# A change to a kernel

A Trainium2 kernel in raw Bass. Each change is traced through the code before it is run; then its result is given, and at the end why.

## The inputs

From the reference program:

~~~python
D_MODEL = 1024
BATCH = 1
SEQ = 1024
DEPTH = 1
HEAD_DIM = 64
N_Q_HEADS = 8
N_KV_HEADS = 2
GQ = N_Q_HEADS // N_KV_HEADS
WINDOW = 128
BLOCK = 128
ROPE_THETA = 10000.0
D_A = N_Q_HEADS * HEAD_DIM
D_KV = N_KV_HEADS * HEAD_DIM
CHUNK = 128
N_GROUPS = 4
D_B = D_MODEL // 2
GROUP_W = D_B // N_GROUPS
EPS = 1e-6
NEG = -1e30
SPLIT_SIZES = [D_A, D_KV, D_KV, D_A,
               D_B, D_B, D_B,
               2 * D_MODEL]
SPLIT_IDX = [int(s) for s in np.cumsum(SPLIT_SIZES)[:-1]]
D_IN = int(sum(SPLIT_SIZES))
DEPTH_2 = 2
PLE_DIM = 256
N_MIXERS = 2
GLA_HEADS = 4
GLA_KEY_DIM = D_MODEL // 2
GLA_VAL_DIM = D_MODEL
GLA_DK = GLA_KEY_DIM // GLA_HEADS
GLA_DV = GLA_VAL_DIM // GLA_HEADS
GLA_GATE_RANK = 16
GLA_GATE_NORMALIZER = 16.0
GLA_CHUNK = 64
GLA_IN = 2 * GLA_KEY_DIM + 2 * GLA_VAL_DIM + GLA_GATE_RANK
FOX_HEADS = 16
FOX_WIDTH = D_MODEL
FOX_HD = FOX_WIDTH // FOX_HEADS
FOX_BLOCK = 128
FOX_IN = 4 * FOX_WIDTH + FOX_HEADS
N_GLA = (DEPTH_2 + 1) // 2
def setup_inputs(seed=0):
    out = dict(first_inputs(seed))
    for name, value in second_inputs(seed + 1).items():
        if name != "x":
            out[name + "_2"] = value
    return out
def setup_inputs(seed=0):
    import zlib
    import numpy as np
    out = dict(_drawn_inputs(seed))
    spreads = {}
    factors = {'g_post': 2.891,
     'sinks': 8.0,
     'ln_v_g': 7.106,
     'ln_v_b': 8.0,
     'norm_mixer_2': 2.978,
     'gla_b_a_2': 2.836,
     'gla_o_norm_2': 6.101,
     'fox_q_norm_2': 8.0,
     'fox_k_norm_2': 8.0,
     'ple_norm_2': 8.0,
     'final_norm_2': 2.728}
    for name, (base, spread) in spreads.items():
        noise = np.random.default_rng([zlib.crc32(name.encode()), seed]).standard_normal(out[name].shape)
        drawn = base * np.exp(spread * noise) if base else spread * noise
        out[name] = __import__('jax').numpy.asarray(drawn.astype(out[name].dtype))
    for name, factor in factors.items():
        out[name] = (out[name] * factor).astype(out[name].dtype)
    return out
~~~

## The kernel

This version passes the check below. Parts that the changes do not touch are left out, as marked.

~~~python
from contextlib import ExitStack
import numpy as np
import concourse.bass as bass
from concourse import mybir
F32 = mybir.dt.float32
F32R = mybir.dt.float32r
I32 = mybir.dt.int32
ALU = mybir.AluOpType
ACT = mybir.ActivationFunctionType
AX = mybir.AxisListType
P = 128
D = 1024
S = 1024
KC = D // P
NB = S // P
HALF = 512
# ... lines 17 to 20 left out
GLA_HEADS, GLA_RANK = 4, 16
# ... lines 22 to 24 left out
T_PJ, T_WO, T_LR, T_GLA, T_GO, T_PLE0 = 38, 46, 54, 55, 79, 87
T_F, T_FOX, T_FO, T_PLE1, N_TILES = 95, 96, 128, 136, 144
RAW_SLOTS, W_SLOTS = 2, 4
U_Q, U_K, U_V, U_G, U_VB, U_ZA, U_U, U_ZB = 0, 4, 5, 6, 22, 26, 30, 34
# ... lines 29 to 36 stand in the diff
COL = {}
_at = 0
for _name, _n in _COLS:
    COL[_name] = (_at, _n)
    _at += _n
N_COLS = _at
ROW = {"sinks": (0, 8), "ln_g": (8, 512), "ln_b": (520, 512), "b_s": (1032, 512), "b_a": (1544, 512)}
# ... lines 44 to 47 left out
def build(nc, xT, pT, pos, cols, rows, mats, w_ada, w_tiles, ws_t, w_a2, ple_w, outT):
    ctx = ExitStack()
    base = (nc.sbuf_base + 31) // 32 * 32
    KB = 1024
    def sb(name, shape, at, dt=F32):
        return nc.alloc_sbuf_tensor_at(name, shape, dt, offset=base + int(at * KB))
    def sem(name):
        return ctx.enter_context(nc.semaphore(name))
    AH = sb("AH", [P, KC, S], 0, F32R)
    AL = sb("AL", [P, KC, S], 32, F32R)
    Y = sb("Y", [P, KC, S], 64)
    RAW = sb("RAW", [P, RAW_SLOTS, D], 96)
    WH = sb("WH", [P, W_SLOTS, D], 104, F32R)
    WL = sb("WL", [P, W_SLOTS, D], 120, F32R)
    CC = 136
# ... lines 63 to 71 left out
    GG = sb("GG", [P, KC], CC + 0.625)
    CACT = sb("CACT", [P, KC], CC + 0.65625)
    assert CC + 0.6875 <= 144 and N_COLS * 4 <= 480
    X = sb("X", [P, KC, S], 144)
    SQ = sb("SQ", [P, 2, S], 176)
    SQL = sb("SQL", [P, 2, S], 196)
    TN = sb("TN", [P, 2, S], 184)
    RS = sb("RS", [P, S], 192)
    SPARE = sb("SPARE", [P, 1], 206.25)
    RC = sb("RC", [P, NB], 206.5)
# ... lines 82 to 98 left out
    VSH = sb("VSH", [P, 2, 2, P], 184, F32R)
    VSL = sb("VSL", [P, 2, 2, P], 186, F32R)
    PR = sb("PR", [P, 2, 4, 2 * P], 188)
    PTH = sb("PTH", [P, 2, 4 * P], 196, F32R)
    PTL = sb("PTL", [P, 2, 4 * P], 200, F32R)
    SIG = sb("SIG", [P, 2, S], 80)
    NMAX = sb("NMAX", [P, 2, 4], 204)
    NM = sb("NM", [P, 2, 4], 204.0625)
    DEN = sb("DEN", [P, 2, 4], 204.125)
# ... lines 108 to 114 left out
    VNH = sb("VNH", [P, 2, HALF], 164, F32R)
    VNL = sb("VNL", [P, 2, HALF], 168, F32R)
    WSF = sb("WSF", [P, GROUPS, P], 172)
    WSH = sb("WSH", [P, GROUPS, P], 176, F32R)
    WSL = sb("WSL", [P, GROUPS, P], 178, F32R)
# ... lines 120 to 132 left out
    psG = ctx.enter_context(nc.psum_tensor("psG", [P, 4, HALF], F32))
    psA = ctx.enter_context(nc.psum_tensor("psA", [P, 4, HALF], F32))
    def unit(b):
        return psG[:, 2 * b:2 * b + 2, :].rearrange("p a f -> p (a f)")
    def pair(b):
        return psA[:, 2 * b:2 * b + 2, :].rearrange("p a f -> p (a f)")
    def mat(name):
        return MATS[:, MAT[name], :]
    def col(name, j=0):
        return COLS[:, COL[name][0] + j:COL[name][0] + j + 1]
    consts_loaded = sem("consts_loaded")
    x_part = [sem(f"x_part{i}") for i in range(4)]
    x_loaded = sem("x_loaded")
# ... lines 146 to 149 left out
    w_split = sem("w_split")
    tile_begun = sem("tile_begun")
    psum_full = sem("psum_full")
    a_free = sem("a_free")
    psum_free = sem("psum_free")
    a_high = sem("a_high")
    a_ready = sem("a_ready")
    sq_ready = sem("sq_ready")
# ... lines 158 to 164 stand in the diff
    tn_ready = sem("tn_ready")
    dve_step = sem("dve_step")
    act_step = sem("act_step")
    r_ready = sem("r_ready")
    class Chain:
        def __init__(self, eng, s):
            self.eng, self.sem, self.base, self.it, self.per, self.loc = eng, s, 0, 0, 0, 0
        def link(self, ins):
            ins.then_inc(self.sem, 1)
            self.loc += 1
            self.eng.wait_ge(self.sem, self.it * self.per + (self.base + self.loc))
        def loop(self, it, per):
            self.base, self.loc, self.it, self.per = self.base + self.loc, 0, it, per
        def done(self, n):
# ... lines 179 to 216 left out
    x_upd = sem("x_upd")
# ... lines 218 to 238 left out
        def cut(t, turn, i, first=False):
# ... lines 240 to 251 left out
    def three(out, wh, wl, xh, xl, start, stop):
        first = nc.tensor.matmul(out, wh, xh, start=start, stop=False)
        nc.tensor.matmul(out, wh, xl, start=False, stop=False)
        return first, nc.tensor.matmul(out, wl, xh, start=False, stop=stop)
# ... lines 256 to 262 left out
    def gemm(pe, t, u, slot, b, halves=(0, 1), kw=range(KC), ka=range(KC), begun=1, fill=None, free=True, release=False):
        if 0 in halves:
            pe.wait_ge(w_split, t + 1)
            if free:
                pe.wait_ge(psum_free, u - 1)
        mark = Begin(begun)
        def part(h, w, a, first, last):
            ws = slice(w * P, (w + 1) * P)
            xs = slice(h * HALF, (h + 1) * HALF)
            f, l = three(psG[:, 2 * b + h, :], WH[:, slot, ws], WL[:, slot, ws], AH[:, a, xs], AL[:, a, xs], first, last)
            mark.mark(f)
            return l
        kk = list(zip(kw, ka))
        if fill is None and not release:
            for h in halves:
                for n, (w, a) in enumerate(kk):
                    l = part(h, w, a, n == 0, n == len(kk) - 1)
        else:
            for n, (w, a) in enumerate(kk):
                if fill is not None:
                    pe.wait_ge(a_ready, KC * fill + a + 1)
                for h in halves:
                    l = part(h, w, a, n == 0, n == len(kk) - 1)
                if release and n < KC - 1:
                    l.then_inc(a_free, 1)
        if 1 in halves:
            l.then_inc(psum_full, 1)
    def gemm_slices(pe, t, u, slot, b, fill=None, begins=0, free=True):
        mark = Begin(1)
        order = [(h, c) for h in range(2) for c in range(KC)] if fill is None else [(h, c) for c in range(KC) for h in range(2)]
        def cut(h, c):
# ... lines 294 to 299 left out
            ws, xs = slice(c * P, (c + 1) * P), slice(h * HALF, (h + 1) * HALF)
# ... lines 301 to 303 left out
            if (h, c) == order[-1]:
                l.then_inc(psum_full, 1)
        for h, c in order:
            yield lambda h=h, c=c: cut(h, c)
    LAG = 4
    def side_by_side(first, second, fill, free=True):
        one = list(gemm_slices(nc.tensor, *first, fill, 0, free))
        two = list(gemm_slices(nc.tensor, *second, fill, 2 * (KC - LAG), free))
        for n in range(KC + LAG):
            behind = n - LAG
# ... lines 314 to 330 stand in the diff
    def pe_recip(pe, k):
        pe.wait_ge(rc_ready, k + 1)
        for n in range(NB):
            l = nc.tensor.transpose(psA[:, n // 4, (n % 4) * P:(n % 4 + 1) * P], RC[:, n:n + 1].to_broadcast([P, P]), mat("ident"))
        l.then_inc(rs_full, 1)
# ... lines 336 to 338 left out
    def pe_ada_direct(pe, i):
        if i == 0:
            pe.wait_ge(rc_ready, 1)
# ... lines 342 to 351 left out
            l = nc.tensor.matmul(ada_out(i)[0][:, n:n + 1], ASUM[i][:, n * P:(n + 1) * P], mat("ones")[:, 0:1], start=True, stop=True)
# ... lines 353 to 369 left out
            l = nc.tensor.transpose(psA[:, n // 4, (n % 4) * P:(n % 4 + 1) * P], M2[:, n * P:(n + 1) * P], mat("ident"))
        l.then_inc(v_turned, 1)
    def pe_swa(pe):
        def body(it, first, last=False):
            for i in range(4):
# ... lines 375 to 398 left out
                        l = nc.tensor.transpose(psA[:, 2 + hf, j * P:(j + 1) * P], PR[:, i % 2, j, hf * P:(hf + 1) * P], mat("ident"))
# ... lines 400 to 402 left out
                else:
                    pe_tokens(pe, T_VB, U_VB, [2, 3], 1, (0,))
                pe.wait_ge(pt_ready, u + 1)
                for hf in range(2):
                    _, l = three(psA[:, 2, :], VSH[:, i // 2, hf, :], VSL[:, i // 2, hf, :], PTH[:, hf, :], PTL[:, hf, :], hf == 0, hf == 1)
                l.then_inc(o_full, 1)
        gemm(pe, T_G, U_G, T_G % 4, 0, halves=(0,))
        body(0, True)
# ... lines 411 to 427 stand in the diff
                    for c in range(KC):
                        blk, ws = slice(n * P, (n + 1) * P), slice(c * P, (c + 1) * P)
                        wh, wl = WH[:, side, ws], WL[:, side, ws]
                        f, l = three(psG[:, 2 * b + h, s * width:(s + 1) * width], AH[:, c, blk], AL[:, c, blk], wh, wl, c == 0, c == KC - 1)
                        mark.mark(f)
            l.then_inc(psum_full, 1)
    def pe_sgu(pe):
        pe_tokens(pe, T_VB, U_VB, [2, 3], 0, (1,))
# ... lines 436 to 440 left out
    def pe_spatial(pe, j):
        if j == 0:
            pe.wait_ge(ws_ready, 1)
        for n in (2 * j, 2 * j + 1):
# ... lines 445 to 447 left out
            for g in range(GROUPS):
                gs = slice(g * P, (g + 1) * P)
                _, l = three(psA[:, n % 2, gs], VNH[:, n % 2, gs], VNL[:, n % 2, gs], WSH[:, g, :], WSL[:, g, :], True, True)
# ... lines 451 to 460 left out
        def tile(j, i, fill=None):
# ... lines 462 to 466 left out
    def pe_out(pe, t0, u0, fill, begun=0, release=False):
        for j in range(begun, KC):
            gemm(pe, t0 + j, u0 + j, (t0 + j) % 4, (u0 + j) % 2, fill=fill if j == 0 else None, release=release and j == KC - 1)
    def act_table(f):
        nc.scalar.activation(SPARE[:, :], mat("ones")[:, 0:1], f)
    def act_fill(act, f, src, ready, j, shift=None):
        act.wait_ge(ready[0], ready[1])
        if shift is None:
            nc.scalar.activation(AH[:, j, :], src, ACT.Copy).then_inc(a_high, 1)
        else:
# ... lines 477 to 499 stand in the diff
    def act_block1_in(act):
        act.wait_ge(consts_loaded, 48)
        nc.scalar.activation(CACT[:, :], COLS[:, COL["c"][0]:COL["c"][0] + KC], ACT.Silu).then_inc(cact_ready, 1)
        nc.scalar.activation(IDR[:, :], mat("ident"), ACT.Copy).then_inc(r_ready, 1)
        nc.scalar.activation(HIDE[:, :, :], MATS[:, MAT["hide_all"]:MAT["hide_all"] + 3, :], ACT.Copy).then_inc(r_ready, 1)
        for j in range(KC):
            act_squares(act, 0, j, X[:, j, :], (x_part[j // 2], 16))
        act_root(act, 0)
        act.wait_ge(rope_angle, 1)
        nc.scalar.activation(ABSR[:, :], RED[:, :], ACT.Abs).then_inc(act_step, 1)
        act.wait_ge(act_step, 1)
        nc.scalar.activation(COS[:, :], ABSR[:, :], ACT.Sin, bias=col("half_pi"), scale=-1.0).then_inc(rope_ready, 1)
# ... lines 512 to 521 left out
    def act_swa(act):
# ... lines 523 to 532 left out
        def body(it, first, last=False):
            for i in range(4):
# ... lines 535 to 542 left out
                for j in range(4):
                    nc.scalar.activation(PR[:, i % 2, j, :], psA[:, j // 2, (j % 2) * 256:(j % 2 + 1) * 256], ACT.Exp,
                                         bias=NM[:, i % 2, j:j + 1], accum_out=DEN[:, i % 2, j:j + 1])
# ... lines 546 to 572 left out
    def act_sgu(act):
# ... lines 574 to 576 left out
        for name, dst in (("ln_g", LNG[:, :]), ("ln_b", LNB[:, :]), ("b_s", BSB[:, :, :].rearrange("p g f -> p (g f)"))):
            at, n = ROW[name]
# ... lines 579 to 608 left out
    def act_merge(act):
# ... lines 610 to 617 left out
        act_fill(act, 1, Y[:, KC - 1, :], (y_gated, 12), KC - 1)
        with act.Fori(1, 4) as it:
            for b in range(2):
                act.wait_ge(m_ready, it * 2 + (b - 1))
                load(it * 2 + b, b)
        for j in range(KC):
# ... lines 624 to 639 stand in the diff
        dve.wait_ge(consts_loaded, 48)
        link(nc.vector.tensor_scalar(NSINK[:, :], SINK[:, :], -1.0, None, ALU.mult))
        dve.wait_ge(pos_loaded, 16)
        link(nc.vector.tensor_copy(ANG[:, :], POSI[:, :]))
        link(nc.vector.tensor_scalar(ANG[:, :], ANG[:, :], col("inv_freq"), None, ALU.mult))
        magic = 1.5 * 2.0 ** 23
        link(nc.vector.tensor_scalar(TURN[:, :], ANG[:, :], 1.0 / (2 * np.pi), magic, ALU.mult, ALU.add))
        link(nc.vector.tensor_scalar(TURN[:, :], TURN[:, :], -magic, None, ALU.add))
        hi = 6.28125
        mid = float(np.floor((2 * np.pi - hi) * 2 ** 21) / 2 ** 21)
        lo = float(2 * np.pi - hi - mid)
# ... lines 651 to 666 left out
    def dve_ada(dve, i, at):
        dve.wait_ge(ada_done, i + 1)
        b0 = COL["b_ada"][0] + at
# ... lines 670 to 675 left out
    def dve_low(f, j, src):
        nc.vector.wait_ge(a_high, KC * f + j + 1)
        nc.vector.tensor_tensor(AL[:, j, :], src, AH[:, j, :].bitcast(F32), ALU.subtract).then_inc(a_ready, 1)
    def dve_square(dve, k, j):
        dve.wait_ge(sq_ready, KC * k + j + 1)
        if j >= 2:
# ... lines 682 to 690 stand in the diff
        if k:
            dve_rs(dve, k)
        dve.wait_ge(rs_full, k + 1)
        def low(j):
            nc.vector.wait_ge(a_high, KC * f + j + 1)
            if shift is None:
                nc.vector.tensor_tensor(AL[:, j, :], TN[:, j % 2, :], AH[:, j, :].bitcast(F32), ALU.subtract).then_inc(a_ready, 1)
            else:
                nc.vector.scalar_tensor_tensor(AL[:, j, :], TN[:, j % 2, :], shift(j), AH[:, j, :].bitcast(F32),
                                               ALU.add, ALU.subtract).then_inc(a_ready, 1)
        for j in range(KC):
            if j >= 2:
                dve.wait_ge(a_ready, KC * f + j - 1)
            nc.vector.scalar_tensor_tensor(TN[:, j % 2, :], X[:, j, :], gain(j), pair(0), ALU.mult, ALU.mult).then_inc(tn_ready, 1)
            if j:
                dve.wait_ge(tn_ready, KC * n_fill + j)
                low(j - 1)
        dve.wait_ge(tn_ready, KC * n_fill + KC)
        low(KC - 1)
    def dve_rotate(dve, u, scale, dst):
# ... lines 711 to 713 left out
        for q in range(4):
            src, to = slice(32 * q, 32 * q + 32), slice(32 * (q ^ 1), 32 * (q ^ 1) + 32)
# ... lines 716 to 839 left out
    def dve_merge(dve):
        dve.wait_ge(y_gated, 12)
        dve_low(1, KC - 1, Y[:, KC - 1, :])
        def merge(it, b, ahead=0):
# ... lines 844 to 849 left out
            dve.wait_ge(psum_full, j * 2 + (U_PJ + 2))
            nc.vector.tensor_tensor(MB[:, b, :], unit(1), GB[:, b, :], ALU.mult).then_inc(psum_free, 1)
            dve.wait_ge(psum_free, j * 2 + (U_PJ + 2))
            nc.vector.tensor_tensor(Y[:, bass.ds(j, 1), :].rearrange("p a f -> p (a f)"), GA[:, b, :], MB[:, b, :],
                                    ALU.add).then_inc(m_ready, 1)
        with dve.Fori(0, 3) as it:
            for b in range(2):
                merge(it, b)
        merge(3, 0)
        merge(3, 1, KC // 2)
# ... lines 860 to 884 stand in the diff
    GRP = 2 * P
    QIH, QIL = sb("QIH", [P, S], 144, F32R), sb("QIL", [P, S], 148, F32R)
    KIH, KIL = sb("KIH", [P, S], 152, F32R), sb("KIL", [P, S], 156, F32R)
    GVH, GVL = sb("GVH", [P, NB, DV], 160, F32R), sb("GVL", [P, NB, DV], 168, F32R)
    KF = sb("KF", [P, S], 176)
    QF = sb("QF", [P, S], 180)
    DC = sb("DC", [P, S], 184)
    ATL = sb("ATL", [P, S], 184, F32R)
    KTH, KTL = sb("KTH", [P, NB, DK], 188, F32R), sb("KTL", [P, NB, DK], 192, F32R)
# ... lines 894 to 897 left out
    ALR = sb("ALR", [P, S], 207)
    STH, STL = sb("STH", [P, 2, DV], 211, F32R), sb("STL", [P, 2, DV], 213, F32R)
    LAH = sb("LAH", [P, NB, P], 215)
    EX = sb("EX", [P, S], 215)
# ... lines 902 to 906 left out
    PH, PL = sb("PH", [P, 2, S], 64, F32R), sb("PL", [P, 2, S], 72, F32R)
    PWH, PWL = sb("PWH", [P, 2, S], 80, F32R), sb("PWL", [P, 2, S], 88, F32R)
    RSB = sb("RSB", [P, S], 196)
    SG = sb("SG", [P, 2, S], 184)
    parked = sem("parked")
    x_early = sem("x_early")
    x_late = sem("x_late")
    wa_loaded = sem("wa_loaded")
# ... lines 915 to 946 left out
    achain.base = 1
    alink = achain.link
    def gla_units(h):
        first = U_GLA + GLA_UNITS * h
        names = ["k", "v0", "v1"] + (["next_la", "g0", "g1", "next_q"] if h < GLA_HEADS - 1 else ["g0", "g1"])
        u = {n: first + 2 + i for i, n in enumerate(names)}
        u["la"], u["q"] = (gla_units(h - 1)[n] for n in ("next_la", "next_q")) if h else (first, first + 1)
        return u
# ... lines 955 to 957 left out
    GLA_FILL_LAST = [4, 4, 0, 1, 4, 3, 4, 2]
    GLA_FILL_TURN_LAST = {3: 2, 5: 2, 7: 4}
    GLA_BEGUN = 2
# ... lines 961 to 978 stand in the diff
        pe.wait_ge(on_ready, h * 4 + (g + 1))
        for d in range(2):
            for b in range(2):
                at = d * GRP + b * P
                l = nc.tensor.transpose(psA[:, 2 + g % 2, at:at + P], OT[:, b, d * P:(d + 1) * P], mat("ident"))
        l.then_inc(ot_full, 1)
    def pe_gla_head(pe, h):
        u, t = gla_units(h), T_GLA + 6 * h
        more = h + 1 < GLA_HEADS
        pe.wait_ge(psum_free, u["la"] + 1)
        if h:
            pe.wait_ge(st_upd, h * N_ST)
# ... lines 991 to 1000 stand in the diff
        for n in range(NB):
            l = nc.tensor.transpose(psA[:, 2 + n // 4, (n % 4) * P:(n % 4 + 1) * P], KF[:, n * P:(n + 1) * P], mat("ident"))
        l.then_inc(kdt_full, 1)
        pe.wait_ge(qk_ready, h * 2 + 2)
        pe.wait_ge(dc_ready, h + 1)
        for n in range(NB):
            bs = slice(n * P, (n + 1) * P)
            _, l = three(psA[:, n // 4, (n % 4) * P:(n % 4 + 1) * P], KIH[:, bs], KIL[:, bs], QIH[:, bs], QIL[:, bs], True, True)
# ... lines 1009 to 1019 left out
        def fill(n):
            for _ in range(n):
                if queue:
                    queue.pop(0)()
        if not more:
            fill(GLA_AHEAD_LAST)
        def kv(n):
            if n >= 2:
                pe.wait_ge(st_upd, h * N_ST + (n - 1))
            _, l = three(psA[:, n % 2, 0:DV], KTH[:, n, :], KTL[:, n, :], GVH[:, n, :], GVL[:, n, :], True, True)
# ... lines 1030 to 1039 left out
        for n in range(NB):
# ... lines 1041 to 1054 left out
            if n:
                pe.wait_ge(st_ready, h * N_ST + n)
                bs = slice(n * P, (n + 1) * P)
                _, l = three(out(n), QIH[:, bs], QIL[:, bs], STH[:, (n - 1) % 2, :], STL[:, (n - 1) % 2, :], False, n % 2 == 1)
# ... lines 1059 to 1067 left out
    def act_gla_in(act):
        act.wait_ge(x_upd, KC)
        act.dma_start(park, X[:, :, :]).then_inc(parked, 16)
        act.wait_ge(r_ready, 2)
        act.wait_ge(ws_masked, 1)
        act.dma_start(WA2[0:GLA_RANK, :], w_a2).then_inc(wa_loaded, 16)
        at, n = ROW["b_a"]
        act.dma_start(WA2[GLA_RANK:GLA_RANK + 1, :], rows[:, at:at + n]).then_inc(wa_loaded, 16)
    def act_gla(act):
        act.wait_ge(lr_ones, 1)
        act.wait_ge(psum_full, U_LR + 1)
        nc.scalar.activation(ALR[0:GLA_RANK, :], unit(U_LR % 2)[0:GLA_RANK, :], ACT.Copy).then_inc(psum_free, 1)
        act_gla_logits(act, 0)
# ... lines 1081 to 1088 stand in the diff
        u = gla_units(h)
        more = h + 1 < GLA_HEADS
        def buf(x):
            return unit(u[x] % 2)
        act.wait_ge(dc_ready, h + 1)
        nc.scalar.activation(QF[:, :], DC[:, :], ACT.Exp)
        nc.scalar.activation(KF[:, :], DC[:, :], ACT.Exp, scale=-1.0)
        nc.scalar.activation(FE[:, :], FD[:, :], ACT.Exp).then_inc(e_ready, 1)
        act.wait_ge(psum_free, u["q"] + 1)
        nc.scalar.activation(QIH[:, :], QF[:, :], ACT.Copy).then_inc(qh_ready, 1)
        act.wait_ge(psum_free, u["k"] + 1)
        nc.scalar.activation(KIH[:, :], KF[:, :], ACT.Copy).then_inc(kh_ready, 1)
# ... lines 1101 to 1137 left out
    def dve_gla_in(dve):
        nc.vector.memset(ALR[0:GLA_RANK + 1, :], 1.0).then_inc(lr_ones, 1)
    def dve_gla(dve):
        dve.wait_ge(parked, 16)
        dve.wait_ge(a_ready, KC * 4)
        dve_gla_logits(dve, 0)
        for h in range(GLA_HEADS):
            dve_gla_head(dve, h)
    def dve_gla_logits(dve, h):
# ... lines 1147 to 1153 stand in the diff
            dve.wait_ge(psum_free, gla_units(h)["g1"] + 1)
        for d in range(2):
            y = Y[:, 2 * h + d, g * GRP:(g + 1) * GRP]
            l = nc.vector.scalar_tensor_tensor(y, psA[:, 2 + g % 2, d * GRP:(d + 1) * GRP], col("o_gain", d), y, ALU.mult, ALU.mult)
        l.then_inc(og_read, 1)
    def dve_gla_head(dve, h):
        u = gla_units(h)
        more = h + 1 < GLA_HEADS
        def buf(x):
            return unit(u[x] % 2)
        dve.wait_ge(cum_full, h + 1)
        cum = pair(0).rearrange("p (n t) -> p n t", t=P)
        link(nc.vector.tensor_scalar(MID[:, :], cum[:, :, HALF_BLOCK - 1], 1.0, None, ALU.mult))
        link(nc.vector.tensor_tensor(FD[:, :], cum[:, 0:N_ST, P - 1], MID[:, 0:N_ST], ALU.subtract))
        nc.vector.tensor_tensor(FD[:, :], FD[:, :], MID[:, 1:NB], ALU.add)
        nc.vector.tensor_tensor(DC[:, :].rearrange("p (n t) -> p n t", t=P), cum, MID[:, :].unsqueeze(2).to_broadcast([P, NB, P]),
                                ALU.subtract).then_inc(dc_ready, 1)
# ... lines 1171 to 1183 stand in the diff
            dve.wait_ge(vh_ready, h * 2 + (x + 1))
            nc.vector.tensor_tensor(GVL[:, 4 * x:4 * x + 4, :].rearrange("p n f -> p (n f)"), buf(f"v{x}"),
                                    GVH[:, 4 * x:4 * x + 4, :].rearrange("p n f -> p (n f)").bitcast(F32), ALU.subtract).then_inc(psum_free, 1)
        dve.wait_ge(kdth_ready, h + 1)
        nc.vector.tensor_tensor(KTL[:, :, :].rearrange("p n f -> p (n f)"), pair(1),
                                KTH[:, :, :].rearrange("p n f -> p (n f)").bitcast(F32), ALU.subtract).then_inc(kdt_ready, 1)
        dve.wait_ge(at_full, h + 1)
        link(nc.vector.tensor_scalar(ATF[:, :], pair(0), 3e38, -3e38, ALU.min, ALU.max))
        nc.vector.tensor_tensor(ATF[:, :].rearrange("p (n f) -> p n f", f=P), ATF[:, :].rearrange("p (n f) -> p n f", f=P),
                                mat("causal_sum").unsqueeze(1).to_broadcast([P, NB, P]), ALU.mult).then_inc(atf_ready, 1)
# ... lines 1194 to 1197 left out
        def update(n):
            dve.wait_ge(kv_full, h * N_ST + (n + 1))
            new = psA[:, n % 2, 0:DV]
            if n == 0:
                nc.vector.tensor_copy(STF[:, 0, :], new).then_inc(st_upd, 1)
                return
            dve.wait_ge(st_upd, h * N_ST + n)
            if n >= 2:
                dve.wait_ge(st_ready, h * N_ST + (n - 1))
            nc.vector.scalar_tensor_tensor(STF[:, n % 2, :], STF[:, (n - 1) % 2, :], FE[:, n - 1:n], new, ALU.mult, ALU.add).then_inc(st_upd, 1)
        def low(n):
            dve.wait_ge(st_high, h * N_ST + (n + 1))
            nc.vector.scalar_tensor_tensor(STL[:, n % 2, :], STF[:, n % 2, :], FE[:, n:n + 1], STH[:, n % 2, :].bitcast(F32),
                                           ALU.mult, ALU.subtract).then_inc(st_ready, 1)
# ... lines 1212 to 1235 left out
    X_LATE = [slice(7, 8), slice(1, 8, 2)]
# ... lines 1237 to 1240 left out
    def act_mixer_out(act, layer, f, u0, k, y_ready, early):
        for j in range(early, KC):
            act_fill(act, f, Y[:, j, :], y_ready(j), j)
            if j == KC - 1:
                late = X_LATE[layer]
                act.dma_start(X[:, late, :], park[:, late, :]).then_inc(x_late, 16)
        for j in range(KC):
# ... lines 1248 to 1251 left out
            if j in (0, 2):
# ... lines 1253 to 1256 left out
                dst = PWH if j else PH
# ... lines 1258 to 1276 left out
    def dve_mixer_out(dve, layer, f, u0, k, early):
        for j in range(early, KC):
            dve_low(f, j, Y[:, j, :])
        for j in range(KC):
# ... lines 1281 to 1291 left out
            if j in (0, 2):
                n = 2 * layer + j // 2
                high, low = (PWH, PWL) if j else (PH, PL)
# ... lines 1295 to 1300 left out
    def pe_ple(pe, layer, t0, u0, f, k):
        for j in range(KC):
# ... lines 1303 to 1314 left out
            for h in range(2):
                hs = slice(h * HALF, (h + 1) * HALF)
                for c in range(2):
                    _, l = three(psG[:, 2 * b + h, :], PWH[:, c, js], PWL[:, c, js], PH[:, c, hs], PL[:, c, hs], c == 0, c == 1)
# ... lines 1319 to 1339 left out
    def act_root_fill(act, k, n_fill, f, done):
        act_root(act, k)
        act.wait_ge(psum_full, done)
        act_norm_fill(act, k, n_fill, f)
# ... lines 1344 to 1421 left out
        lo = max(n * P, h * HALF)
# ... lines 1423 to 1457 left out
        for cut in v[:4]:
            cut()
        pe_fox_sums(pe, 0, 1)
        for cut in v[4:6]:
# ... lines 1462 to 1468 left out
        for cut in v[6:12]:
            cut()
        pe_fox_spread(pe, 0, 1)
        for cut in v[12:] + gate:
# ... lines 1473 to 1484 left out
        def fill(n, of=queue):
            for _ in range(n):
                if of:
                    of.pop(0)()
# ... lines 1489 to 1545 left out
            l = nc.tensor.transpose(psA[:, n // 4, (n % 4) * P:(n % 4 + 1) * P], VF[:, n * P:(n + 1) * P], mat("ident"))
# ... lines 1547 to 1749 left out
    def dve_fox_pair(dve, p, more):
# ... lines 1751 to 1762 left out
        def low(j):
            r, h, n, lo, w = piece(j)
            dve.wait_ge(ft_high, p * N_P + (j + 1))
            nc.vector.tensor_tensor(FTL[:, j % 2, 0:w], PF[:, j % 2, 0:w], FTH[:, j % 2, 0:w].bitcast(F32), ALU.subtract).then_inc(ft_ready, 1)
# ... lines 1767 to 1838 left out
    def _(sp):
# ... lines 1840 to 1843 left out
    def _(pool):
        pool_stream(pool)
    @block.tensor
    def _(pe):
        pe_block1_in(pe)
        pe_swa(pe)
# ... lines 1850 to 1860 stand in the diff
        pe_sum(pe, 4)
        pe_recip(pe, 4)
        pe_fox(pe)
        pe_out(pe, T_FO, U_FO, 7, FOX_BEGUN, True)
        pe_ple(pe, 1, T_PLE1, U_PLE1, 8, 5)
        pe_sum(pe, 6)
        pe_recip(pe, 6)
    @block.scalar
    def _(act):
        act_block1_in(act)
        act_swa(act)
        act_sgu(act)
# ... lines 1873 to 1882 stand in the diff
        act_fox_in(act)
        act_root_fill(act, 4, 2, 6, U_F)
        act_fox(act)
        act_mixer_out(act, 1, 7, U_FO, 5, lambda j: (fo_read, 4 * (j + 1)), N_FOX_CUT)
        act_ple(act, 1, U_PLE1, 6, 2)
        act_root(act, 6)
    @block.vector
    def _(dve):
        dve_block1_in(dve)
        dve_swa(dve)
        dve_sgu(dve)
# ... lines 1894 to 1901 stand in the diff
        dve_norm_fill(dve, 4, 2, 6, lambda j: col("norm1", j))
        dve_fox(dve)
        dve_mixer_out(dve, 1, 7, U_FO, 5, N_FOX_CUT)
        dve_ple(dve, 1, U_PLE1, 6, 2)
# ... lines 1906 to 1909 left out
def _weight_tiles(x):
# ... lines 1911 to 1913 left out
    at = np.cumsum([0, a, kv, kv, a, HALF, HALF, HALF, 2 * D])
# ... lines 1915 to 1923 left out
    tiles = chunks(paired(q)) + [k, v] + chunks(g) + vb
# ... lines 1925 to 2001 left out
~~~

## The check

Each version is built for the chip and then run in the instruction-level simulator with its race detector on. The run must end, and the outputs must be finite and agree with the reference within bounds. A version can fail by a data race, a semaphore race, a deadlock, NaN or inf, wrong values, a read of memory that it has not written, or a refusal by the build. The simulator fills memory that was never written with NaN and refuses most reads of bytes that still belong to an earlier tile.

## Change 1, to the kernel above

~~~diff
--- before.py
+++ after.py
@@ -29,8 +29,7 @@
 U_PJ, U_WO, U_LR, U_GLA, U_GO, U_PLE0 = 38, 54, 62, 63, 91, 99
 U_F, U_FOX, U_FO, U_PLE1, N_UNITS = 115, 116, 148, 156, 172
 GLA_UNITS = 7
-PE_NORM = 2
-PE_CHUNKS = 4
+SPLIT_NORM = 2
 _COLS = [("g_pre", 8), ("g_post", 8), ("b_ada", 24), ("c", 8), ("norm0", 8), ("norm1", 8), ("ple0", 8),
          ("ple1", 8), ("final", 8), ("o_gain", 2), ("q_gain", 1), ("k_gain", 1), ("b_f", 1),
          ("inv_freq", 1), ("rope_sign", 1), ("eps", 1), ("eps64", 1), ("half_pi", 1)]
@@ -158,7 +157,18 @@
     sq_used = sem("sq_used")
     sum_full = sem("sum_full")
     rms_ready = sem("rms_ready")
-    sq_late = sem("sq_late")
+    wo_full = sem("wo_full")
+    wo_free = sem("wo_free")
+    lo_squares = sem("lo_squares")
+    lo_added = sem("lo_added")
+    lo_sums = sem("lo_sums")
+    lo_root = sem("lo_root")
+    lo_rec = sem("lo_rec")
+    lo_spread = sem("lo_spread")
+    lo_upd = sem("lo_upd")
+    lo_tn = sem("lo_tn")
+    lo_high = sem("lo_high")
+    lo_ready = sem("lo_ready")
     sum_added = sem("sum_added")
     rc_ready = sem("rc_ready")
     rs_full = sem("rs_full")
@@ -314,17 +324,114 @@
             for cut in one[2 * n:2 * n + 2] + (two[2 * behind:2 * behind + 2] if behind >= 0 else []):
                 cut()
     def sq_base(k):
-        return (KC - 1) * k - (KC - 1 - PE_CHUNKS if k > PE_NORM else 0)
+        return (KC - 1) * k + (1 if k > SPLIT_NORM else 0)
     def pe_sums(src, at):
         for n in range(NB):
             l = nc.tensor.matmul(psA[:, 2, at + n:at + n + 1], src[:, n * P:(n + 1) * P], mat("ones")[:, 0:1], start=True, stop=True)
         return l
-    def pe_squares(pe):
-        for j in range(PE_CHUNKS):
-            pe.wait_ge(sq_ready, KC * PE_NORM + j + 1)
-            pe_sums(SQ[:, j % 2, :], NB * j).then_inc(sq_used, 1)
-        pe.wait_ge(sq_late, KC - 1 - PE_CHUNKS)
-        pe_sums(RS, NB * PE_CHUNKS).then_inc(sum_full, 1)
+    LO, HI = slice(0, HALF), slice(HALF, S)
+    WHOLE = KC // 2
+    def pe_half_sums(src, h, at):
+        for n in range(NB // 2):
+            s = (NB // 2 * h + n) * P
+            l = nc.tensor.matmul(psA[:, 2, at + n:at + n + 1], src[:, s:s + P], mat("ones")[:, 0:1], start=True, stop=True)
+            if n < NB // 2 - 1:
+                third = l
+        return third, l
+    def pe_half_spread(h):
+        for n in range(NB // 2):
+            m = NB // 2 * h + n
+            l = nc.tensor.transpose(psA[:, h, n * P:(n + 1) * P], RC[:, m:m + 1].to_broadcast([P, P]), mat("ident"))
+        return l
+    def half_cut(out, slot, c, cols):
+        ws = slice(c * P, (c + 1) * P)
+        return three(out, WH[:, slot, ws], WL[:, slot, ws], AH[:, c, cols], AL[:, c, cols], c == 0, c == KC - 1)
+    def pe_block1_out(pe):
+        for j in range(WHOLE):
+            gemm(pe, T_WO + j, U_WO + j, (T_WO + j) % 4, (U_WO + j) % 2, fill=2 if j == 0 else None)
+        for j in range(WHOLE, KC):
+            pe.wait_ge(w_split, T_WO + j + 1)
+            if j == WHOLE:
+                pe.wait_ge(psum_free, U_WO + WHOLE - 1)
+            elif j == WHOLE + 2:
+                pe.wait_ge(psum_free, U_WO + WHOLE)
+            for c in range(KC):
+                f, l = half_cut(psG[:, j - WHOLE, :], (T_WO + j) % 4, c, LO)
+                if j == WHOLE and c == 0:
+                    f.then_inc(tile_begun, 1)
+            l.then_inc(wo_full, 1)
+        for j in range(WHOLE, KC):
+            pe.wait_ge(wo_free, j - WHOLE + 1)
+            for c in range(KC):
+                f, l = half_cut(psG[:, j - WHOLE, :], (T_WO + j) % 4, c, HI)
+                if j > WHOLE and c == 0:
+                    f.then_inc(tile_begun, 1)
+                if (j, c) == (WHOLE, 2):
+                    pe.wait_ge(lo_added, KC - WHOLE)
+                    pe_half_sums(RS, 0, 0)[1].then_inc(lo_sums, 1)
+                elif (j, c) == (WHOLE, 5):
+                    pe.wait_ge(lo_rec, 1)
+                    pe_half_spread(0).then_inc(lo_spread, 1)
+            l.then_inc(psum_full, 1)
+        pe.wait_ge(lo_added, KC - WHOLE + KC - 1)
+        pe_half_sums(RS, 0, 4)[1].then_inc(lo_sums, 1)
+        pe.wait_ge(lo_rec, 2)
+        pe_half_spread(0).then_inc(lo_spread, 1)
+    def pe_gla_begin(pe):
+        lag, q = 2, T_GLA % 4
+        for n in range(KC + lag):
+            if n < KC:
+                if n == 0:
+                    pe.wait_ge(w_split, T_LR + 1)
+                    pe.wait_ge(psum_free, U_WO + 5)
+                pe.wait_ge(lo_ready, n + 1)
+                f, l = half_cut(psG[:, 0, :], T_LR % 4, n, LO)
+                if n == 0:
+                    f.then_inc(tile_begun, 1)
+            if n >= lag:
+                if n == lag:
+                    pe.wait_ge(w_split, T_GLA + 1)
+                    pe.wait_ge(psum_free, U_WO + 7)
+                half_cut(psG[:, 2, :], q, n - lag, LO)
+            if n == 2:
+                pe.wait_ge(sq_used, sq_base(2))
+                pe_half_sums(RS, 1, 8)[1].then_inc(sum_full, 1)
+            elif n == 5:
+                pe.wait_ge(rc_ready, 2)
+                pe_half_spread(1).then_inc(rs_full, 1)
+        pe.wait_ge(w_split, T_GLA + 2)
+        for c in range(KC):
+            half_cut(psA[:, 3, :], (T_GLA + 1) % 4, c, LO)
+        for j in range(KC):
+            pe.wait_ge(sq_ready, KC * SPLIT_NORM + j + 1)
+            third, l = pe_half_sums(SQ[:, j % 2, :], 1, 16 + 4 * j)
+            if j < KC - 1:
+                l.then_inc(sq_used, 1)
+            else:
+                third.then_inc(sq_used, 1)
+                l.then_inc(sum_full, 1)
+        pe.wait_ge(rc_ready, 3)
+        pe_half_spread(1).then_inc(rs_full, 1)
+        for n in range(KC + lag):
+            if n < KC:
+                pe.wait_ge(a_ready, KC * 3 + n + 1)
+                _, l = half_cut(psG[:, 1, :], T_LR % 4, n, HI)
+                if n == KC - 1:
+                    l.then_inc(psum_full, 1)
+            if n >= lag:
+                f, l = half_cut(psG[:, 3, :], q, n - lag, HI)
+                if n == KC:
+                    f.then_inc(tile_begun, 1)
+                if n == KC + lag - 1:
+                    l.then_inc(psum_full, 1)
+        pe.wait_ge(wa_loaded, 32)
+        pe.wait_ge(psum_free, U_LR + 1)
+        pe_gla_logits(pe, 0)
+        for c in range(KC):
+            f, l = half_cut(psA[:, 2, :], (T_GLA + 1) % 4, c, HI)
+            if c == 0:
+                f.then_inc(tile_begun, 1)
+        l.then_inc(psum_full, 1)
     def pe_sum(pe, k):
         pe.wait_ge(sq_used, sq_base(k + 1))
         pe_sums(RS, 0).then_inc(sum_full, 1)
@@ -411,17 +518,16 @@
         with pe.Fori(1, 3) as it:
             body(it, False)
         body(3, False, True)
-    def pe_tokens(pe, t, u, tiles, begun, units, b0=None):
+    def pe_tokens(pe, t, u, tiles, begun, units, free=None):
         width = len(tiles) * P
         lo, hi = min(tiles), max(tiles) + 1
         side = slice(lo, hi, (hi - lo - 1) // (len(tiles) - 1))
-        b0 = u % 2 if b0 is None else b0
         per = HALF // width
         mark = Begin(begun)
         pe.wait_ge(w_split, t + len(tiles))
         for v in units:
-            b = (b0 + v) % 2
-            pe.wait_ge(psum_free, u + (v - 1))
+            b = (u + v) % 2
+            pe.wait_ge(psum_free, free[v] if free else u + (v - 1))
             for h in range(2):
                 for s in range(per):
                     n = (2 * v + h) * per + s
@@ -477,23 +583,17 @@
             nc.scalar.activation(AH[:, j, :], src, ACT.Identity, bias=shift).then_inc(a_high, 1)
     def act_squares(act, k, j, src, ready):
         act.wait_ge(ready[0], ready[1])
-        own = j == (PE_CHUNKS if k == PE_NORM else 0)
-        late = j - PE_CHUNKS - 1 if k == PE_NORM else -1
-        if own and k:
+        if j == 0 and k:
             act.wait_ge(sum_full, k)
-        elif late >= 2:
-            act.wait_ge(sq_late, late - 1)
-        elif late < 0 and not own and (j >= 3 or k):
-            act.wait_ge(sq_used, sq_base(k) + max(j - (1 if k == PE_NORM else 2), 0))
-        dst = RS[:, :] if own else SQL[:, late % 2, :] if late >= 0 else SQ[:, j % 2, :]
+        elif j and (j >= 3 or k):
+            act.wait_ge(sq_used, sq_base(k) + max(j - 2, 0))
+        dst = SQ[:, j % 2, :] if j else RS[:, :]
         nc.scalar.activation(dst, src, ACT.Square).then_inc(sq_ready, 1)
     def act_root(act, k):
-        if k == PE_NORM:
-            act.wait_ge(sum_added, 1)
-        else:
-            act.wait_ge(sum_full, k + 1)
-        sums = RC[:, :] if k == PE_NORM else psA[:, 2, 0:NB]
-        nc.scalar.activation(RC[:, :], sums, ACT.Sqrt, bias=col("eps"), scale=1.0 / D).then_inc(rms_ready, 1)
+        act.wait_ge(sum_full, k + 1)
+        nc.scalar.activation(RC[:, :], psA[:, 2, 0:NB], ACT.Sqrt, bias=col("eps"), scale=1.0 / D).then_inc(rms_ready, 1)
+    def act_half_root(h, src):
+        return nc.scalar.activation(RC[:, 4 * h:4 * h + 4], src, ACT.Sqrt, bias=col("eps"), scale=1.0 / D)
     def act_norm_fill(act, k, n_fill, f, shift=None):
         for j in range(KC):
             act_fill(act, f, TN[:, j % 2, :], (tn_ready, KC * n_fill + j + 1), j, None if shift is None else shift(j))
@@ -624,16 +724,64 @@
             if j in (0, KC // 2):
                 act.wait_ge(psum_full, U_WO - 1 + j // 4)
             act_fill(act, 2, Y[:, j, :], (m_ready, j + 1), j)
-    def act_project(act, u0, k, f):
-        for j in range(KC):
-            act_squares(act, k, j, unit((u0 + j) % 2), (psum_full, u0 + j + 1))
-            act.wait_ge(a_ready, KC * (f + 1))
-            nc.scalar.activation(Y[:, j, :], unit((u0 + j) % 2), ACT.Copy).then_inc(psum_free, 1)
-        act_root(act, k)
     def act_block1_out(act):
         act.wait_ge(m_ready, KC)
         act.dma_start(X[:, :, :], xT.rearrange("c p s -> p c s")).then_inc(x_loaded, 16)
-        act_project(act, U_WO, 1, 2)
+        for j in range(WHOLE):
+            act_squares(act, 1, j, unit((U_WO + j) % 2), (psum_full, U_WO + j + 1))
+            act.wait_ge(a_ready, KC * 3)
+            nc.scalar.activation(Y[:, j, :], unit((U_WO + j) % 2), ACT.Copy).then_inc(psum_free, 1)
+        for j in range(WHOLE, KC):
+            act.wait_ge(wo_full, j - WHOLE + 1)
+            if j < WHOLE + 2:
+                act.wait_ge(sq_used, sq_base(1) + j - 2)
+            else:
+                act.wait_ge(lo_added, j - WHOLE - 1)
+            nc.scalar.activation(SQ[:, j % 2, LO], psG[:, j - WHOLE, :], ACT.Square).then_inc(lo_squares, 1)
+            nc.scalar.activation(Y[:, j, LO], psG[:, j - WHOLE, :], ACT.Copy).then_inc(wo_free, 1)
+        act.wait_ge(lo_sums, 1)
+        act_half_root(0, psA[:, 2, 0:4]).then_inc(lo_root, 1)
+        def updated(j):
+            act.wait_ge(lo_upd, j + 1)
+            if j >= 3:
+                act.wait_ge(lo_added, KC - WHOLE + j - 2)
+            dst = SQL[:, j % 2, LO] if j else RS[:, LO]
+            nc.scalar.activation(dst, X[:, j, LO], ACT.Square).then_inc(lo_squares, 1)
+        def square_hi(j):
+            act.wait_ge(psum_full, U_WO + j + 1)
+            if j >= WHOLE + 2:
+                act.wait_ge(sq_used, sq_base(1) + j - 2)
+            nc.scalar.activation(SQ[:, j % 2, HI], psG[:, j - WHOLE, :], ACT.Square).then_inc(sq_ready, 1)
+        def copy_hi(j):
+            nc.scalar.activation(Y[:, j, HI], psG[:, j - WHOLE, :], ACT.Copy).then_inc(psum_free, 1)
+        behind = {0: 4, 2: 5, 5: 6}
+        for j in range(KC):
+            updated(j)
+            if j in behind:
+                square_hi(behind[j])
+                copy_hi(behind[j])
+        square_hi(KC - 1)
+        act.wait_ge(lo_sums, 2)
+        act_half_root(0, psA[:, 2, 4:8]).then_inc(lo_root, 1)
+        copy_hi(KC - 1)
+        def fill_lo(j):
+            act.wait_ge(lo_tn, j + 1)
+            nc.scalar.activation(AH[:, j, LO], TN[:, j % 2, LO], ACT.Copy).then_inc(lo_high, 1)
+        fill_lo(0)
+        act.wait_ge(sum_full, 2)
+        act_half_root(1, psA[:, 2, 8:12]).then_inc(rms_ready, 1)
+        for j in range(1, KC):
+            fill_lo(j)
+        for j in range(KC):
+            act.wait_ge(x_upd, j + 1)
+            act.wait_ge(sq_used, sq_base(2) + j - 1)
+            nc.scalar.activation(SQ[:, j % 2, HI], X[:, j, HI], ACT.Square).then_inc(sq_ready, 1)
+        act_gla_in(act)
+        act.wait_ge(sum_added, 1)
+        act_half_root(1, RC[:, 4:8]).then_inc(rms_ready, 1)
+        for j in range(KC):
+            act.wait_ge(tn_ready, KC + j + 1)
+            nc.scalar.activation(AH[:, j, HI], TN[:, j % 2, HI], ACT.Copy).then_inc(a_high, 1)
     chain = Chain(nc.vector, dve_step)
     link = chain.link
     def dve_rope_tables(dve):
@@ -682,9 +830,6 @@
             dve.wait_ge(sq_used, sq_base(k) + j - 1)
         nc.vector.tensor_tensor(RS[:, :], RS[:, :], SQ[:, j % 2, :], ALU.add).then_inc(sq_used, 1)
     def dve_rs(dve, k):
-        if k == PE_NORM:
-            dve.wait_ge(sum_full, k + 1)
-            nc.vector.tensor_reduce(RC[:, :], psA[:, 2, 0:(PE_CHUNKS + 1) * NB].rearrange("p (j n) -> p n j", n=NB), AX.X, ALU.add).then_inc(sum_added, 1)
         dve.wait_ge(rms_ready, k + 1)
         nc.vector.reciprocal(RC[:, :], RC[:, :]).then_inc(rc_ready, 1)
     def dve_norm_fill(dve, k, n_fill, f, gain, shift=None):
@@ -860,25 +1005,75 @@
         for j in range(KC // 2, KC):
             dve_low(2, j, Y[:, j, :])
     def dve_block1_out(dve):
-        def late(j):
-            n = j - PE_CHUNKS - 1
-            dve.wait_ge(sq_ready, KC * PE_NORM + j + 1)
-            if n:
-                dve.wait_ge(sq_late, n)
-            nc.vector.tensor_tensor(RS[:, :], RS[:, :], SQL[:, n % 2, :], ALU.add).then_inc(sq_late, 1)
-        for j in range(1, KC):
+        lo, hi = psA[:, 0, :], psA[:, 1, :]
+        def add_lo(j):
+            dve.wait_ge(lo_squares, j - WHOLE + 1)
+            if j == WHOLE:
+                dve.wait_ge(sq_used, sq_base(1) + WHOLE - 1)
+            else:
+                dve.wait_ge(lo_added, j - WHOLE)
+            nc.vector.tensor_tensor(RS[:, LO], RS[:, LO], SQ[:, j % 2, LO], ALU.add).then_inc(lo_added, 1)
+        def add_hi(j):
+            dve.wait_ge(sq_ready, KC + j + 1)
+            dve.wait_ge(sq_used, sq_base(1) + j - 1)
+            nc.vector.tensor_tensor(RS[:, HI], RS[:, HI], SQ[:, j % 2, HI], ALU.add).then_inc(sq_used, 1)
+        def add_updated(j):
+            dve.wait_ge(lo_squares, KC - WHOLE + j + 1)
+            if j > 1:
+                dve.wait_ge(lo_added, KC - WHOLE + j - 1)
+            nc.vector.tensor_tensor(RS[:, LO], RS[:, LO], SQL[:, j % 2, LO], ALU.add).then_inc(lo_added, 1)
+        def update(j, cols, spread, done):
+            if j >= 2:
+                dve.wait_ge(done, j - 1)
+            link(nc.vector.scalar_tensor_tensor(TN[:, j % 2, cols], Y[:, j, cols], GG[:, j:j + 1], spread, ALU.mult, ALU.mult))
+            nc.vector.tensor_tensor(X[:, j, cols], X[:, j, cols], TN[:, j % 2, cols], ALU.add).then_inc(done, 1)
+        def fill(j, cols, spread, base, tn, high, ready):
+            def low(j):
+                dve.wait_ge(high, base[1] + j + 1)
+                nc.vector.tensor_tensor(AL[:, j, cols], TN[:, j % 2, cols], AH[:, j, cols].bitcast(F32), ALU.subtract).then_inc(ready, 1)
+            if j < KC:
+                if j >= 2:
+                    dve.wait_ge(ready, base[1] + j - 1)
+                nc.vector.scalar_tensor_tensor(TN[:, j % 2, cols], X[:, j, cols], col("norm0", j), spread, ALU.mult, ALU.mult).then_inc(tn, 1)
+            if j:
+                dve.wait_ge(tn, base[0] + j)
+                low(j - 1)
+        for j in range(1, WHOLE):
             dve_square(dve, 1, j)
-        dve_rs(dve, 1)
+        for j in range(WHOLE, KC):
+            add_lo(j)
+        dve.wait_ge(lo_root, 1)
+        nc.vector.reciprocal(RC[:, 0:4], RC[:, 0:4]).then_inc(lo_rec, 1)
+        dve.wait_ge(lo_spread, 1)
+        dve.wait_ge(x_loaded, 16)
+        behind = {1: 4, 4: 5, 6: 6}
+        for j in range(KC):
+            update(j, LO, lo, lo_upd)
+            if j >= 2:
+                add_updated(j - 1)
+            if j in behind:
+                add_hi(behind[j])
+        add_updated(KC - 1)
+        add_hi(KC - 1)
+        dve.wait_ge(lo_root, 2)
+        nc.vector.reciprocal(RC[:, 0:4], RC[:, 0:4]).then_inc(lo_rec, 1)
+        dve.wait_ge(lo_spread, 2)
+        for j in range(KC + 1):
+            fill(j, LO, lo, (0, 0), lo_tn, lo_high, lo_ready)
+            if j == 2:
+                dve.wait_ge(rms_ready, 2)
+                nc.vector.reciprocal(RC[:, 4:8], RC[:, 4:8]).then_inc(rc_ready, 1)
         dve.wait_ge(rs_full, 2)
-        dve.wait_ge(x_loaded, 16)
         for j in range(KC):
-            if j >= 2:
-                dve.wait_ge(x_upd, j - 1)
-            link(nc.vector.scalar_tensor_tensor(TN[:, j % 2, :], Y[:, j, :], GG[:, j:j + 1], pair(0), ALU.mult, ALU.mult))
-            nc.vector.tensor_tensor(X[:, j, :], X[:, j, :], TN[:, j % 2, :], ALU.add).then_inc(x_upd, 1)
-            if j > PE_CHUNKS + 1:
-                late(j - 1)
-        late(KC - 1)
+            update(j, HI, hi, x_upd)
+        dve_gla_in(dve)
+        dve.wait_ge(sum_full, 3)
+        nc.vector.tensor_reduce(RC[:, 4:8], psA[:, 2, 16:16 + 4 * KC].rearrange("p (j n) -> p n j", n=4), AX.X, ALU.add).then_inc(sum_added, 1)
+        dve.wait_ge(rms_ready, 3)
+        nc.vector.reciprocal(RC[:, 4:8], RC[:, 4:8]).then_inc(rc_ready, 1)
+        dve.wait_ge(rs_full, 3)
+        for j in range(KC + 1):
+            fill(j, HI, hi, (KC, KC * 3), tn_ready, a_high, a_ready)
     DK, DV = P, 2 * P
     HALF_BLOCK = P // 2
     N_ST = NB - 1
@@ -961,18 +1156,16 @@
     GLA_CUT = {2: (0, 1), 3: (2, 3), 4: (4,), 5: (5,)}
     N_GLA_CUT = 6
     def pe_gla(pe):
-        gemm(pe, T_LR, U_LR, T_LR % 4, U_LR % 2, fill=3)
-        pe.wait_ge(wa_loaded, 32)
-        pe.wait_ge(psum_free, U_LR + 1)
-        pe_gla_logits(pe, 0)
-        gemm(pe, T_GLA, gla_units(0)["q"], T_GLA % 4, gla_units(0)["q"] % 2)
+        pe_gla_begin(pe)
         for h in range(GLA_HEADS):
             pe_gla_head(pe, h)
+    def gla_buf(h, x):
+        return unit((gla_units(h)[x] + (h == 0 and x in ("la", "q"))) % 2)
     def pe_gla_logits(pe, h):
         u = gla_units(h)["la"]
         pe.wait_ge(psum_free, u - 1)
         for n in range(NB):
-            l = nc.tensor.matmul(psG[:, 2 * (u % 2) + n // 4, (n % 4) * P:(n % 4 + 1) * P], ALR[0:GLA_RANK + 1, n * P:(n + 1) * P],
+            l = nc.tensor.matmul(gla_buf(h, "la")[:, n * P:(n + 1) * P], ALR[0:GLA_RANK + 1, n * P:(n + 1) * P],
                                  WA2[:, h * P:(h + 1) * P], start=True, stop=True)
         l.then_inc(psum_full, 1)
     def pe_gla_turn(pe, h, g):
@@ -991,10 +1184,10 @@
         for n in range(NB):
             l = nc.tensor.matmul(psA[:, n // 4, (n % 4) * P:(n % 4 + 1) * P], LAH[:, n, :], mat("decay_sum"), start=True, stop=True)
         l.then_inc(cum_full, 1)
-        gemm(pe, t + 1, u["k"], (t + 1) % 4, u["k"] % 2)
         if h:
+            gemm(pe, t + 1, u["k"], (t + 1) % 4, u["k"] % 2)
             pe_gla_turn(pe, h - 1, 3)
-        pe_tokens(pe, t + 2, u["v0"], [(t + 2) % 4, (t + 3) % 4], 1, (0, 1))
+        pe_tokens(pe, t + 2, u["v0"], [(t + 2) % 4, (t + 3) % 4], 1, (0, 1), None if h else (u["q"], u["q"] + 1))
         pe.wait_ge(psum_free, u["k"] + 1)
         if h:
             pe.wait_ge(og_read, h * 4)
@@ -1081,8 +1274,8 @@
         for h in range(GLA_HEADS):
             act_gla_head(act, h)
     def act_gla_logits(act, h):
-        act.wait_ge(psum_full, gla_units(h)["la"] + 1)
-        alink(nc.scalar.activation(EX[:, :], unit(gla_units(h)["la"] % 2), ACT.Abs))
+        act.wait_ge(psum_full, gla_units(h)["la" if h else "q"] + 1)
+        alink(nc.scalar.activation(EX[:, :], gla_buf(h, "la"), ACT.Abs))
         alink(nc.scalar.activation(EX[:, :], EX[:, :], ACT.Exp, scale=-1.0))
         nc.scalar.activation(EX[:, :], EX[:, :], ACT.Ln, bias=mat("ones")[:, 0:1]).then_inc(la_log, 1)
     def act_gla_head(act, h):
@@ -1147,7 +1340,7 @@
         u = gla_units(h)["la"]
         dve.wait_ge(la_log, h + 1)
         dve.wait_ge(psum_free, u)
-        nc.vector.scalar_tensor_tensor(LAH[:, :, :].rearrange("p n f -> p (n f)"), unit(u % 2), 0.0, EX[:, :], ALU.min, ALU.subtract).then_inc(psum_free, 1)
+        nc.vector.scalar_tensor_tensor(LAH[:, :, :].rearrange("p n f -> p (n f)"), gla_buf(h, "la"), 0.0, EX[:, :], ALU.min, ALU.subtract).then_inc(psum_free, 1)
     def dve_gla_out(dve, h, g):
         dve.wait_ge(ot_full, h * 4 + (g + 1))
         if g == 0:
@@ -1171,13 +1364,16 @@
         dve.wait_ge(e_ready, h + 1)
         dve.wait_ge(psum_full, u["q"] + 1)
         dve.wait_ge(psum_free, u["q"])
-        nc.vector.scalar_tensor_tensor(QF[:, :], buf("q"), DK ** -0.5, QF[:, :], ALU.mult, ALU.mult).then_inc(psum_free, 1)
+        nc.vector.scalar_tensor_tensor(QF[:, :], gla_buf(h, "q"), DK ** -0.5, QF[:, :], ALU.mult, ALU.mult).then_inc(psum_free, 1)
         dve.wait_ge(qh_ready, h + 1)
         nc.vector.tensor_tensor(QIL[:, :], QF[:, :], QIH[:, :].bitcast(F32), ALU.subtract).then_inc(qk_ready, 1)
         dve.wait_ge(psum_full, u["k"] + 1)
-        nc.vector.tensor_tensor(KF[:, :], buf("k"), KF[:, :], ALU.mult).then_inc(psum_free, 1)
         if h:
+            nc.vector.tensor_tensor(KF[:, :], buf("k"), KF[:, :], ALU.mult).then_inc(psum_free, 1)
             dve_gla_out(dve, h - 1, 3)
+        else:
+            nc.vector.tensor_tensor(KF[:, LO], psA[:, 3, :], KF[:, LO], ALU.mult)
+            nc.vector.tensor_tensor(KF[:, HI], psA[:, 2, :], KF[:, HI], ALU.mult).then_inc(psum_free, 1)
         dve.wait_ge(kh_ready, h + 1)
         nc.vector.tensor_tensor(KIL[:, :], KF[:, :], KIH[:, :].bitcast(F32), ALU.subtract).then_inc(qk_ready, 1)
         for x in range(2):
@@ -1850,11 +2046,7 @@
         pe_sgu(pe)
         pe_gating(pe)
         pe_merge(pe)
-        pe_out(pe, T_WO, U_WO, 2)
-        pe_sum(pe, 1)
-        pe_recip(pe, 1)
-        pe_squares(pe)
-        pe_recip(pe, 2)
+        pe_block1_out(pe)
         pe_gla(pe)
         pe_out(pe, T_GO, U_GO, 4, GLA_BEGUN, True)
         pe_ple(pe, 0, T_PLE0, U_PLE0, 5, 3)
@@ -1873,10 +2065,6 @@
         act_gating(act)
         act_merge(act)
         act_block1_out(act)
-        for j in range(KC):
-            act_squares(act, 2, j, X[:, j, :], (x_upd, j + 1))
-        act_gla_in(act)
-        act_root_fill(act, 2, 1, 3, U_LR)
         act_gla(act)
         act_mixer_out(act, 0, 4, U_GO, 3, lambda j: (og_read, 4 * (j // 2) + 4), N_GLA_CUT)
         act_ple(act, 0, U_PLE0, 4, 1)
@@ -1894,8 +2082,6 @@
         dve_gating(dve)
         dve_merge(dve)
         dve_block1_out(dve)
-        dve_gla_in(dve)
-        dve_norm_fill(dve, 2, 1, 3, lambda j: col("norm0", j))
         dve_gla(dve)
         dve_mixer_out(dve, 0, 4, U_GO, 3, N_GLA_CUT)
         dve_ple(dve, 0, U_PLE0, 4, 1)
~~~

### Trace

1. Hunks in order.
- Constants: `SPLIT_NORM = 2` replaces `PE_NORM` and `PE_CHUNKS`.
- Semaphores: `sq_late` goes; `wo_full`, `wo_free` and ten `lo_*` arrive.
- PE: `sq_base`, `pe_half_sums` (psA bank 2), `pe_half_spread` (psA bank h), `half_cut`, `pe_block1_out` (psG banks 0..3), `pe_gla_begin` (psG 0..3, psA 2 and 3).
- `pe_tokens`: a `free` list replaces `b0`.
- ACT: `act_squares` and `act_root` simplified; `act_block1_out` works in halves of SQ, SQL, RS, Y, RC, AH.
- DVE: `dve_rs` trimmed; `dve_block1_out` works in halves of RS, TN, X, RC, AL.
- GLA: `gla_buf` moves head 0's `la` to unit 0 and `q` to unit 1; head 0's `k` sits in psA 3 (LO) and psA 2 (HI).
- Engine bodies: calls replaced accordingly.

2. Do psG banks and `psum_free` agree in `pe_block1_out`? U_WO = 54. Tile j=4 waits `psum_free` 57, so unit 56 (banks 0, 1) is free. Tile j=6 waits 58, so unit 57 (banks 2, 3) is free. LO fills bank j-4 and increments `wo_full`; ACT squares and copies it, then increments `wo_free`; HI of j waits `wo_free` j-3. The same bank is rewritten only after ACT's copy.

3. Weight slots: tiles 50..53 lie in slots 2, 3, 0, 1. Tile 53 needs 49 finished, which the `tile_begun` at `j == WHOLE and c == 0` in the LO pass shows. Tiles 51..53 mark their start in the HI pass, each after the previous tile's last use. T_LR = 54 marks after 53 is done, T_GLA = 55 at n == 8 after LR's last cut at n == 7, and 56 at psA 2's first cut. The splitter's own code is left out, but these counts keep their old meaning.

4. Square counts in the out projection. `dve_square` for j=1..3 brings `sq_used` to 10. ACT's j=4 waits 9, j=5 waits 10, j=6 waits `lo_added` 1, j=7 waits 2; each matches the last reader of that SQ slot. `add_hi(4)` waits `sq_ready` 13 = 8+4+1 and `sq_used` 10; the four high adds reach 14 = `sq_base(2)`. Eight PE increments then give 22 = `sq_base(3)`.

5. Can the interleaved update hang? PE inside HI j=4 waits `lo_added` 4 at c=2, which `add_lo(4..7)` supplies from squares already issued. At c=5 it waits `lo_rec` 1, from ACT's `lo_root` 1 and DVE's reciprocal. DVE: update(0), update(1), `add_updated(1)` only at j=2; `add_hi(4)` at j=1 needs ACT's `square_hi(4)` after `updated(0)`, which needs `psum_full` 59. PE provides that. Middle trip: DVE j=4 wants `updated(3)`, issued after `square_hi(5)`, whose `psum_full` 60 needs only `wo_free` 2. At j=6, `add_hi(6)` wants `square_hi(6)`, which follows `updated(5)` and waits `sq_used` 11, given by `add_hi(4)`. Last: `lo_added` reaches 4+7 = 11, exactly PE's wait. `lo_sums` 2, `lo_root` 2, `lo_rec` 2 and `lo_spread` 2 follow one after another. This phase runs through.

6. Bank 2 of psA: ACT reads columns 0:4, then 4:8; PE's next write follows `lo_added` 11 and `lo_rec` 2 respectively, both after ACT's reads. The PSUM page of the Trainium skill treats any two engines on one bank and quadrant at once as a collision; here each pair is ordered.

7. Now the low fill, where three queues interleave. What are the counters on entry? `sum_full` is 1: norm 0 contributed one (`act_root` waits `k + 1`), and in `pe_block1_out` the sums increment `lo_sums`, not `sum_full`. `lo_tn`, `lo_high` and `lo_ready` are 0.

8. ACT's queue reads `fill_lo(0)`, then `act.wait_ge(sum_full, 2)`, then the root, and only then `for j in range(1, KC): fill_lo(j)`. So `lo_high` stays at 1 until `sum_full` reaches 2.

9. DVE's queue: fill(0) writes TN slot 0 and gives `lo_tn` 1. fill(1) writes slot 1, gives `lo_tn` 2, then `low(0)` waits `lo_high` 1, satisfied, and `lo_ready` becomes 1. fill(2) waits `lo_ready` 1, writes TN, then `low(1)` does `dve.wait_ge(high, base[1] + j + 1)` = `lo_high` 2. That needs ACT's `fill_lo(1)`, so DVE stops with `lo_ready` at 1.

10. PE's queue in `pe_gla_begin`: n=0 waits `lo_ready` 1 and passes, with `psum_free` 59 long met. n=1 runs `pe.wait_ge(lo_ready, n + 1)`, that is 2. The increment `pe_half_sums(RS, 1, 8)[1].then_inc(sum_full, 1)` stands in trip n=2, after a further wait for `lo_ready` 3.

11. Could something else supply one of these? `lo_high` is incremented only in `fill_lo`, `lo_ready` only in the LO `low`, and the second `sum_full` only at n == 2. The engine queues run in program order; PE's partial reordering, as the tensor engine page of the Trainium skill has it, concerns weight loads and does not carry a matmul or its increment past an unmet wait. Thus PE waits for DVE (`lo_ready` 2), DVE for ACT (`lo_high` 2), ACT for PE (`sum_full` 2). A closed cycle, independent of timing.

12. Is the cycle perhaps broken by DVE's own `rms_ready` wait order? It stands at j == 2 after fill(2), which is never completed; it would add a second dependency in the same direction, not relief.

13. Remaining places, briefly. Head 0: `psum_full` LR 63, q 64, logits 65, k 66; ACT's logit wait is `q`+1 = 65 and frees run 63, 64, 65, 66. `pe_tokens` for v0 waits 64 (la's unit 0 free) and v1 waits 65 (q's unit 1 free). DVE's tensor operands from PSUM are one per instruction in the new KF products. The HI fill has base (8, 24), matching `tn_ready` and `a_ready`. No fault appears there.

14. Weighing: nothing met earlier shows a race or a refused operand, and space is untouched. The cycle of steps 8 to 11 is certain on every schedule, so the forecast is that the run stops with PE, DVE and ACT blocked at the start of the low fill.

Verdict before the run: it deadlocks (chance of passing: 3 in 100).

### Result

The version deadlocked.

~~~text
DeadlockException: Deadlock detected!
simulate(): machine quiescent with 28 timeline(s) still parked — deadlock:
  core 0 I-11652: parked on SemWait { wait: SyncWait { sync_type: semaphore, id: 134, ant_name: Some("lo_high"), wait_mode: sem_ge_imm, wait_value: Some(2), wait_reg: None }, receive_overhead_ns: 7 }
  core 0 I-13099: parked on SemWait { wait: SyncWait { sync_type: semaphore, id: 113, ant_name: Some("w_split"), wait_mode: sem_ge_reg, wait_value: None, wait_reg: Some("SP_tmp_207") }, receive_overhead_ns: 0 }
  core 0 I-299: parked on SemWait { wait: SyncWait { sync_type: semaphore, id: 114, ant_name: Some("tile_begun"), wait_mode: sem_ge_reg, wait_value: None, wait_reg: Some("Pool_tmp_274") }, receive_overhead_ns: 8 }
  core 0 I-3503: parked on SemWait { wait: SyncWait { sync_type: semaphore, id: 135, ant_name: Some("lo_ready"), wait_mode: sem_ge_imm, wait_value: Some(2), wait_reg: None }, receive_overhead_ns: 29 }
[cut]
~~~

## Trying a fix

Steps 8 to 11 found this fault. In the message, which is cut after four entries, `lo_high` 2 is DVE's wait in `low(1)` and `lo_ready` 2 is PE's wait at n = 1; ACT's `sum_full` 2, which closes the cycle, is not among the printed entries. Supplying the sums at n = 0 satisfies ACT's and DVE's present wait positions.

~~~diff
--- before.py
+++ after.py
@@ -394,5 +394,5 @@
                     pe.wait_ge(psum_free, U_WO + 7)
                 half_cut(psG[:, 2, :], q, n - lag, LO)
-            if n == 2:
+            if n == 0:
                 pe.wait_ge(sq_used, sq_base(2))
                 pe_half_sums(RS, 1, 8)[1].then_inc(sum_full, 1)
~~~

At n = 0 PE needs only `lo_ready` 1, which `fill_lo(0)` and `low(0)` give, and `sq_used` 14, reached by `add_hi(7)` before the low fill. Then `sum_full` 2 frees ACT, `rms_ready` 2 and `lo_high` 2 free DVE, and `rc_ready` 2 precedes n = 5. Bank 2 of `psA` is quiet, since `lo_rec` 2 follows ACT's last read. No count changes. The risk is a second fault in the high half that the deadlock hid; its counts agree when followed. Chance of passing: 85 in 100.

The patched version passed the check.

The run confirms that the sums at n = 0 let the low fill and everything behind it finish in the simulator; the patched version was not run on a chip. It cures the fault and gives up only the place of the sums behind trips 1 and 2. The forecast's "PE needs only `lo_ready` 1" and `sq_used` 14 is false: that trip also waits for `w_split` 55 and `psum_free` 59, both independent of the fill. Keeping n = 2 would instead need ACT's wait after `fill_lo(2)` and DVE's `rms_ready` wait after `fill(3)`.

## Why change 1 failed

The rule comes from the code: an increment placed behind a wait that depends on it never fires. Before the change, `pe_sum`, `pe_squares` and both `pe_recip` calls stood ahead of the fill's `gemm`, so no sum waited on the fill. The tensor engine page of the Trainium skill lets only weight loads be pulled ahead, so a chip would hang too.

The trace in hindsight. The forecast of the trace was right, and steps 8 to 11 decided it.

Step 5 is false in "whose `psum_full` 60 needs only `wo_free` 2": PE's HI pass of j = 4 comes first on that queue, so it also needs `wo_free` 1, `lo_added` 4 and `lo_rec` 1. The conclusion stands, as those are supplied earlier.

Step 3 rested partly on the left-out splitter. The deadlocked run had already got past the interleaved update of step 5; the pass of the patched version supports steps 3 and 13 in the simulator.

To carry over. When work whose increment another queue waits for is slotted into a pipeline's loop that runs across engine queues, compare the trip that makes each increment with the pipeline count reachable while its waiter stands still. Here PE's trip n needed `lo_ready` n + 1 while ACT's wait held it at 1.
